# A change to a kernel

A Trainium2 kernel in raw Bass. Each change is traced through the code before it is run; then its result is given, and at the end why.

## The inputs

From the reference program:

~~~python
D_MODEL = 1024
BATCH = 1
SEQ = 512
DEPTH = 1
MEM_LEN = 256
ROPE_THETA = 10000.0
EPS = 1e-6
Q_BLOCK = 128
DSA_HEADS = 8
DSA_HEAD_DIM = 64
IDX_HEADS = 8
IDX_DIM = 64
TOPK_MAX = 256
MLA_HEADS = 8
MLA_NOPE = 64
MLA_ROPE = 32
MLA_QK = MLA_NOPE + MLA_ROPE
MLA_V = 64
MLA_Q_RANK = 256
MLA_KV_RANK = 128
MEM_HEADS = 4
MEM_HEAD_DIM = 64
N_GROUPS = 4
EXPERTS_PER_GROUP = 4
N_EXPERTS = N_GROUPS * EXPERTS_PER_GROUP
TOPK_IN_GROUP = 2
D_EXPERT = 256
DSA_WIDTH = DSA_HEADS * DSA_HEAD_DIM
MLA_WIDTH = MLA_HEADS * MLA_V
IN_SIZES = (DSA_WIDTH, DSA_HEAD_DIM, DSA_HEAD_DIM, IDX_HEADS * IDX_DIM, IDX_DIM, IDX_HEADS,
            MLA_Q_RANK, MLA_KV_RANK, MLA_ROPE, D_MODEL, D_MODEL)
IN_OFFSETS = tuple(int(v) for v in np.cumsum(IN_SIZES)[:-1])
N_IN = int(sum(IN_SIZES))
DEPTH_2 = 2
HEAD_DIM = 64
ROPE_DIM = HEAD_DIM // 4
ROPE_THETA_2 = 500000.0
FOX_HEADS = D_MODEL // (2 * HEAD_DIM)
NSA_HEADS = D_MODEL // (2 * HEAD_DIM)
NSA_KV_GROUPS = 2
CMP_BLOCK = 32
def setup_inputs(seed=0):
    out = dict(first_inputs(seed))
    for name, value in second_inputs(seed + 1).items():
        if name != "x":
            out[name + "_2"] = value
    return out
def setup_inputs(seed=0):
    import zlib
    import numpy as np
    out = dict(_drawn_inputs(seed))
    spreads = {}
    factors = {'dsa_q_norm_g': 8.0,
     'dsa_k_norm_g': 5.503,
     'mla_cq_norm_g': 7.129,
     'mla_ckv_norm_g': 7.236,
     'mla_q_norm_g': 8.0,
     'mla_k_norm_g': 7.876,
     'mem_x_norm_g': 5.473,
     'mem_q_norm_g': 7.843,
     'mem_k_norm_g': 8.0,
     'ev_cmp_pos_k_2': 200.0,
     'ev_cmp_pos_v_2': 78.064,
     'od_lambda_2': 8.0,
     'od_subln_g_2': 200.0,
     'moe_norm_g': 7.529,
     'moe_expert_bias': 8.0,
     'sandwich_g_2': 3.141,
     'mem_norm_g_2': 20.501}
    for name, (base, spread) in spreads.items():
        noise = np.random.default_rng([zlib.crc32(name.encode()), seed]).standard_normal(out[name].shape)
        drawn = base * np.exp(spread * noise) if base else spread * noise
        out[name] = __import__('jax').numpy.asarray(drawn.astype(out[name].dtype))
    for name, factor in factors.items():
        out[name] = (out[name] * factor).astype(out[name].dtype)
    return out
~~~

## The kernel

This version passes the check below. Parts that the changes do not touch are left out, as marked.

~~~python
import math
from collections import deque
from contextlib import ExitStack
import numpy as np
import concourse.bass as bass
import concourse.mybir as mybir
from concourse.alu_op_type import AluOpType as ALU
F32 = mybir.dt.float32
F32R = mybir.dt.float32r
I32 = mybir.dt.int32
ACT = mybir.ActivationFunctionType
AX = mybir.AxisListType.X
T = 512
# ... lines 14 to 18 left out
LOWEST = -3e38
LAM_INIT = 0.8 - 0.6 * math.exp(-0.3)
# ... lines 21 to 27 stand in the diff
NTA = 4
NTD = 2
# ... lines 30 to 94 left out
def shape_constants():
# ... lines 96 to 110 left out
    inv = np.zeros((128, 3), np.float32)
    inv[:, 0] = np.tile(f64, 4)
    f32 = freqs(10000.0, 16)
    inv[:, 1] = np.tile(f32, 8)
# ... lines 115 to 143 left out
class Plan:
# ... lines 145 to 160 left out
        self.at_raw, self.raw_before = rotation_of([RAW_X if r else RAW for r in self.routed])
        halves = [m for m in range(self.n_tiles) if self.split[m]]
        slots, before = rotation_of([HALVES_X if self.routed[m] else HALVES for m in halves])
        self.half = dict(zip(halves, slots))
        self.before = {m: None if b is None else halves[b] for m, b in zip(halves, before)}
# ... lines 166 to 172 left out
    def reachable(self, n, m):
        half, raw = self.before.get(n), self.raw_before[n]
# ... lines 175 to 178 left out
    users, slots, before = {}, [], []
# ... lines 180 to 185 left out
class Side:
    def __init__(self, name, plan, e, pools=()):
        self.name, self.plan, self.e = name, plan, e
# ... lines 189 to 192 left out
    def done(self, *key):
        if not key:
            self.steps += 1
            key = ("step", self.name, self.steps)
        name = f"{SAME.get(key[0], key[0])}_{self.name}"
        self.count[name] = self.count.get(name, 0) + 1
        self.plan.at[key] = (name, self.count[name])
        self.last = key
        return self.plan.sem(name), 1
    def landing(self, name, *key):
        self.count[name] = self.count.get(name, 0) + 16
        self.plan.at[key] = (name, self.count[name])
        self.last = key
        return self.plan.sem(name), 16
# ... lines 207 to 209 left out
    def wait_ge(self, *key):
        key = key or self.last
        if key not in self.plan.at:
            assert self.plan.dry, key
            return
        name, value = self.plan.at[key]
        if value > self.seen.get(name, 0):
            self.seen[name] = value
            self.e.wait_ge(self.plan.sem(name), value)
    def take(self, pool, *key):
        i, after = self.pools[pool].popleft()
        for k in after:
            self.wait_ge(*k)
        self.plan.slot[key] = i
# ... lines 224 to 238 left out
def bc(ap, n):
    return ap.unsqueeze(2).broadcast_to([ap.shape[0], ap.shape[1], n])
def by_tile(ap, n):
    return ap.rearrange("p (i m) -> p i m", i=n)
class Kernel:
    def __init__(self, nc, ctx, dram):
        self.nc, self.dram = nc, dram
        self.plan = Plan(nc, ctx)
# ... lines 247 to 255 left out
        self.raw = sb("raw", [128, RAW, 1024])
# ... lines 257 to 260 left out
            self.Y = own.enter_context(nc.sbuf_tensor("Y", [128, DC, T], F32))
            self.wr = own.enter_context(nc.sbuf_tensor("wr", [128, 2, 160], F32R))
# ... lines 263 to 269 stand in the diff
            self.rows = ob("rows", [128, NQ * ROW])
            self.Xb = ob("Xb", [128, 2, ROW])
            self.aT = ob("aT", [128, 2, 2, 2, 128], F32R)
            self.acts = ob("acts", [128, 2, 256])
            self.below = ob("below", [128, 128])
            self.identr = ob("identr", [128, 128], F32R)
        self.area = sb("area", [128, 24, T])
        self.S = sb("Sb", [128, 2, NQ, T])
# ... lines 278 to 289 left out
        self.stat = sb("stat", [128, NSA + NSD, 32])
# ... lines 291 to 298 left out
    def cs(self, name, j=0, n=None, rows=slice(0, 128)):
        a, w = CONST_AT[name]
# ... lines 301 to 306 stand in the diff
        return (self.wh[:, i, :], self.wl[:, i, :]) if i < HALVES else (self.wh_x[:, i - HALVES, :],
                                                                       self.wl_x[:, i - HALVES, :])
    def bank(self, *key):
        return self.banks[self.plan.slot.get(key, 0)]
# ... lines 311 to 314 left out
    def st_a(self, *key):
        return self.stat[:, self.plan.slot.get(key, 0), :]
    def st_d(self, *key):
        return self.stat[:, NSA + self.plan.slot.get(key, 0), :]
# ... lines 319 to 324 left out
def weights_sp(K, me):
    plan, at, group = K.plan, 0, {}
    for m in range(plan.n_tiles):
# ... lines 328 to 342 left out
            if g in group:
                src = K.dram["d_moe"][bass.ds(group[g], 1), n:n + 1, :, :].rearrange("a b p c -> (a b p) c")
# ... lines 345 to 351 stand in the diff
        split_to(K, me, K.plan.reach[K.plan.tile[key] if key else 0])
def split_to(K, me, last):
    plan = K.plan
    while me.next_split <= last:
        m = me.next_split
        me.next_split += 1
        if not plan.split[m]:
            continue
        raw, (hi, lo) = K.raw_tile(m), K.halves(m)
        if me.name == "act":
            me.wait_ge("raw", m)
            free_half(K, me, m)
            me.e.activation(hi, raw, ACT.Copy).then_inc(*me.done("wh", m))
        elif me.name == ("pool" if (m % 2 or m in plan.low_pool) and not plan.routed[m] else "dve"):
            me.wait_ge("raw", m)
            free_half(K, me, m)
            me.wait_ge("wh", m)
            me.e.tensor_tensor(lo, raw, hi.bitcast(F32), ALU.subtract).then_inc(*me.done("wl", m))
# ... lines 370 to 375 left out
    plan = K.plan
# ... lines 377 to 397 left out
def linear(K, me, key, name, layer, columns, src, m=128, n=T, row0=0, after=None, pool="ps", amid=None):
    bank = K.banks[me.take(pool, *key)]
    keep_warm(K, me, key, bank)
    for k, (hi, lo, ready) in enumerate(src):
# ... lines 402 to 406 left out
        if lo is None:
            me.wait_ge("raw", tile)
# ... lines 409 to 430 left out
def linear_group(K, me, specs, src, norm=None):
# ... lines 432 to 441 left out
        for bank, (key, name, layer, columns, m) in zip(banks, specs):
# ... lines 443 to 454 left out
        for bank, (b, end), (key, name, layer, columns, m) in zip(banks, blocks, specs):
# ... lines 456 to 465 left out
def column_sums(K, me, acc, sq, key, first, last, rows=128, ncol=T, nh=1):
# ... lines 467 to 472 left out
def summed_columns(acc, ncol=T, nh=1):
# ... lines 474 to 476 left out
def spread_root(K, me, key, s, inv, after, rows=128, ncol=T, nh=1):
    bank = K.banks[me.take("ps", *key)]
    keep_warm(K, me, key, bank)
    me.wait_ge(*inv)
    m = rows // nh
    for i in range(ncol // 128):
        if nh == 1:
            mm = turned_column(K, me, bank[0:m, 128 * i:128 * i + 128], s[:, i:i + 1])
            continue
        for g in range(nh):
            mm = me.e.matmul(bank[m * g:m * g + m, 128 * i:128 * i + 128],
                             s[:, nh * i + g:nh * i + g + 1].broadcast_to([128, m]), K.ident, start=True, stop=True)
# ... lines 489 to 500 stand in the diff
def squares_act(K, me, st, k, src, *ready):
# ... lines 502 to 520 left out
    order = summed_tiles(st)
# ... lines 522 to 534 left out
def root_act(K, me, st, acc, summed, width, ncol=T, nh=1):
# ... lines 536 to 538 left out
    me.e.activation(s, summed_columns(acc, ncol, nh), ACT.Sqrt, bias=K.eps, scale=1.0 / width).then_inc(*me.done("root", st))
    me.give("sa", ("stat", st), ("bc", st))
def root_dve(K, me, st, ncol=T, nh=1):
    s = K.st_a("stat", st)[:, 0:ncol // 128 * nh]
    me.wait_ge("root", st)
    me.e.reciprocal(s, s).then_inc(*me.done("inv", st))
def chunk_act(K, me, st, k, *ready):
# ... lines 546 to 552 left out
    me.e.activation(K.hh[:, k, :], x, ACT.Copy, scale=gain).then_inc(*me.done("hi", st, k))
# ... lines 554 to 562 left out
def norm_act(K, me, st):
    i = me.take("sa", "stat", st)
    me.wait_ge("ss", st)
    me.e.activation(K.stat[:, i, 0:NQ], summed_columns(K.ACC), ACT.Sqrt, bias=K.eps, scale=1.0 / D).then_inc(*me.done("root", st))
# ... lines 567 to 570 left out
def norm_root_dve(K, me, st):
# ... lines 572 to 574 left out
    me.e.reciprocal(K.rt[:, :], s).then_inc(*me.done("inv", st))
def norm_spread_dve(K, me, st):
    me.wait_ge("bc", st)
    me.e.tensor_copy(K.R[:, :], K.bank("bc", st)).then_inc(*me.done("R", st))
def hi_act(K, me, key, hi, src, *ready):
    for r in ready:
        me.wait_ge(*r)
    me.e.activation(hi, src, ACT.Copy).then_inc(*me.done("hi", *key))
# ... lines 583 to 586 left out
    bank = K.banks[me.take("ps", "rot", st, n)]
# ... lines 588 to 598 left out
def swap_act(K, me, st, n):
    i = me.take("ta", "swap", st, n)
    me.wait_ge("xh", st, n)
    for r in range(0, 128, 32):
        at = r + 32 if r % 64 == 0 else r - 32
        me.e.activation(K.ta[r:r + 32, i, :], K.tdn("xh", st, n)[at:at + 32, :], ACT.Copy).then_inc(*me.done("swap", st, n))
# ... lines 605 to 619 left out
def item(cols_, dst, rows=128, norm=None, rope=None, m=128, **kw):
    return dict(cols=cols_, dst=dst, rows=rows, norm=norm, rope=rope, m=m, **kw)
def heads_pe(K, me, st, weight, src, items, norm, group, done=False, values=None):
# ... lines 623 to 665 left out
def heads_act(K, me, st, items, norm, group, done=False, lag=2):
# ... lines 667 to 692 left out
def scaled_var_dve(K, me, st, acc, norm, width, nh=1):
# ... lines 694 to 704 left out
def scaled_root_act(K, me, st, nh=1, late=None):
# ... lines 706 to 710 left out
def late_scale_dve(K, me, st, late, nh):
    me.wait_ge("root", st)
    me.e.reciprocal(late[0].rearrange("p (g i) -> p i g", g=nh),
                    K.st_a("stat", st)[:, 0:NQ * nh].rearrange("p (i g) -> p i g", g=nh)).then_inc(*me.done("late", st))
# ... lines 715 to 717 left out
def queries_dve(K, me, st, items, norm):
    for n, it in enumerate(items):
        me.wait_ge("L", st, n)
        me.e.tensor_copy(it["dst"], K.bank("L", st, n)).then_inc(*me.done("xh", st, n))
# ... lines 722 to 724 left out
    me.e.reciprocal(K.rt[:, :], s).then_inc(*me.done("inv", norm))
# ... lines 726 to 729 left out
def heads_dve(K, me, st, items, norm, group, done=False, lag=2, hold=0):
# ... lines 731 to 734 left out
    for step in range(n_ + 3):
# ... lines 736 to 739 left out
        if 0 <= n < n_:
# ... lines 741 to 755 left out
            elif it["norm"]:
                me.wait_ge("rk", st, n)
# ... lines 758 to 771 left out
def heads_pool(K, me, st, items, lag=2):
# ... lines 773 to 780 left out
def values_turn_pe(K, me, st, items, n, ntile, pool="ps"):
    m = items[n]["m"]
    bank = K.banks[me.take(pool, "turn", st, n)]
# ... lines 784 to 786 left out
    tp.then_inc(*me.done("turn", st, n))
# ... lines 788 to 791 left out
def values_pe(K, me, st, items, ntile=NQ, ticks=0, held=0):
# ... lines 793 to 804 left out
def values_copy_act(K, me, st, items, n, ntile):
# ... lines 806 to 808 left out
    me.e.activation(K.ta[0:m, i, 0:128 * ntile], K.bank("L", st, n)[0:m, 0:128 * ntile], ACT.Copy).then_inc(
        *me.done("vc", st, n))
    me.give("ta", ("vc", st, n), ("turn", st, n))
def values_act(K, me, st, items, ntile=NQ, ticks=0, held=0):
    n_ = len(items)
    for step in range(n_ + 2):
# ... lines 815 to 818 left out
        if 0 <= n < n_ - held:
            values_copy_act(K, me, st, items, n, ntile)
def values_out_dve(K, me, st, items, n, ntile, norm=None):
    m = items[n]["m"]
    dst, src = items[n]["dst"], by_tile(K.bank("turn", st, n)[:, 0:m * ntile], ntile)
    me.wait_ge("turn", st, n)
    for k in items[n].get("war", ()):
        me.wait_ge(*k)
    if norm:
        me.wait_ge("inv", norm)
# ... lines 829 to 834 stand in the diff
        if step < n_:
            ahead(K, me, ("L", st, step))
            me.tick(ticks)
        n = step - 2
        if 0 <= n < n_ - 2 * held:
            values_out_dve(K, me, st, items, n, ntile, norm)
def values_pool(K, me, st, items, ticks=0):
# ... lines 842 to 945 left out
    bank = K.ACC
# ... lines 947 to 960 left out
    bank = K.banks[me.take("ps", "rb", a, p)]
# ... lines 962 to 972 left out
def attention_pool(K, me, a, items, ticks=0):
# ... lines 974 to 1057 left out
def attention_pe(K, me, a, items, ticks=0, held=None):
# ... lines 1059 to 1077 left out
def attention_act(K, me, a, items, first=(), pt_first=(), ticks=0, finish=None, held=None):
# ... lines 1079 to 1096 left out
def attention_dve(K, me, a, items, first=(), pt_first=(), ticks=0, values=None, finish=None, held=None):
    pairs = pairs_of(items)
    for step in range(len(pairs) + 2):
# ... lines 1100 to 1112 left out
        if step < len(pairs):
            max_dve(K, me, a, step, pairs[step][0], 1, first)
# ... lines 1115 to 1122 stand in the diff
            for h in range(2):
                turned_copy(K, me, a, p, pairs[p][0], h, pt_free(a, p, pt_first))
# ... lines 1125 to 1127 left out
def scales_act(K, me, a, p, it):
# ... lines 1129 to 1132 left out
    me.e.activation(whole_at(K, it), K.bank("rb", a, p), ACT.Copy).then_inc(*me.done("rbs", a, p))
# ... lines 1134 to 1146 left out
    K.o_last[c] = key
# ... lines 1148 to 1153 left out
def whole_out(K, me, st, at, ready, war):
    for c in range(4):
        if me.name == ("pool" if c % 2 else "dve"):
# ... lines 1157 to 1159 left out
            me.e.tensor_copy(K.area[:, at + c, :], K.O[:, c, :]).then_inc(*me.done("whole", st, c))
def halves_of(K, me, st, c, hi, lo, src, ready, war, eng):
    if me.name == "act":
# ... lines 1163 to 1165 left out
        me.e.activation(hi, src, ACT.Copy).then_inc(*me.done("hi", st, c))
# ... lines 1167 to 1176 left out
def angle_table(K, me, tb, j, pos, scratch, free, war=()):
# ... lines 1178 to 1181 left out
    if me.name == "dve":
# ... lines 1183 to 1187 left out
        me.e.tensor_scalar(ang, posf, K.cs("inv", j, 1), None, ALU.mult).then_inc(*me.done("ang", tb))
# ... lines 1189 to 1238 left out
ORDER = (0, 2, 1, 3)
# ... lines 1240 to 1246 left out
def head_sums(K, me, acc, sq, key, column, ones, first=False, last=False, rows=slice(0, 128)):
# ... lines 1248 to 1251 left out
def key_spread_pe(K, me, n):
    bank = K.banks[me.take("ps", "bc", "mlak", n)]
    inv, at = K.st_a("stat", "mlak"), n // 4 * 4 + ORDER.index(n % 4)
# ... lines 1255 to 1262 left out
    bank = K.banks[me.take("ps", "rot", "mlar", 0)]
# ... lines 1264 to 1299 left out
def square_of(K, me, key, src, summed, rows=slice(0, 128)):
# ... lines 1301 to 1303 left out
def heads_root_act(K, me, st, scale=1.0):
# ... lines 1305 to 1345 left out
    me.e.tensor_tensor(key, key, K.bank("bc", "mlak", n)[0:96, :], ALU.mult).then_inc(*me.done("keys", n))
# ... lines 1347 to 1411 left out
    K.early_gates = (2, 3, 5, 6, 8, 9, 11, 12, 14, 15)
    K.g_idx, K.g_lat, K.g_mla, K.g_ka, K.g_dsa = (2, 3), 5, (None, 6, None, 8, None, 9, None, 11), 12, (14, None, 15)
    K.gate_dve = (14, 15)
# ... lines 1415 to 1418 left out
    K.gate_home = {2: a[:, 16, :], 3: a[:, 17, :], 5: a[:, 18, :], 14: a[:, 0, :], 15: a[:, 1, :]}
    K.gate_war = {2: [], 3: [], 5: [], 14: [("end", "pe", "mla_att")], 15: [("end", "pe", "mla_att")]}
    K.i_idx = [item(cols(A_IW, A_IW + 8) + (None,) * 56 + cols(A_KPE, A_KPE + 32), a[0:96, 19, :], 96, m=96),
               item(cols(A_IK, A_IK + 64) * 2, a[:, 4, :], rope=0)]
    K.i_idx += [item(cols(A_IQ + 128 * c, A_IQ + 128 * c + 128), a[:, c, :], rope=0) for c in range(4)]
    late = K.mis[:, 160:192]
    K.i_qa = [item(cols(A_Q + 128 * c, A_Q + 128 * c + 128), a[:, 20 + c, :], norm=(2, 64, K.sm("g_q")), rope=0,
                   late=(late[:, 8 * c:8 * c + 8], 64 ** -0.5)) for c in range(4)]
# ... lines 1427 to 1431 left out
    K.late_mla, K.src_q, K.src_kv = late, src_q, src_kv
    K.q_head, K.k_head = ([a[:, n + h, :] for h in range(8)] for n in (0, 8))
    K.common = a[COMMON, 19, :]
    K.qr = [K.S[:, 0, 2 + r, :] for r in range(2)]
    K.c_kn = [cols(256 * c, 256 * c + 64) + cols(256 * c + 128, 256 * c + 192) for c in range(4)]
    K.c_qn = [cols(192 * c, 192 * c + 64) + cols(192 * c + 96, 192 * c + 160) for c in range(4)]
    K.c_qr = [sum((cols(96 * (4 * r + h) + 64, 96 * (4 * r + h) + 96) for h in ORDER), ()) for r in range(2)]
    vb = a[:, 16:20, :]
    K.i_vb = [dict(weight="mla_w_ukv", cols=cols(256 * c + 64, 256 * c + 128) + cols(256 * c + 192, 256 * c + 256),
                   src=src_kv, m=128, dst=vb[:, :, 128 * c:128 * c + 128],
                   war=[("kr", 7)] + [("spilled", m) for m in (2, 3, 5)]) for c in range(4)]
    K.i_mla_att = [causal(K.q_head[n][0:96, :], K.k_head[n][0:96, :], 96 ** -0.5, lambda j, n=n: vb[:, j, 64 * n:64 * n + 64],
                          [("qn", n // 2), ("tok", "mlar", 1 + n // 4), ("keys", n)], [("val", "vb", n // 2)], n // 2, K.tri,
                          war=[("end", "pe", "vb")], late=late[:, 8 * (n // 2):8 * (n // 2) + 8],
                          late_tok=[("late", "mlaq")]) for n in range(8)]
    war = [("end", "pe", "mla_att")]
    K.i_ka = [item(cols(A_K, A_K + 64) * 2, a[:, 4, :], norm=(2, 64, K.sm("g_k")), rope=0, war=war)]
    dv = a[:, 5, 0:256].rearrange("p (i m) -> p i m", i=NQ)
    K.i_dv = [dict(weight="w_in", cols=cols(A_V, A_V + 64), src=K.h("n0"), m=64, dst=dv, war=war)]
    def dsa_mask(i):
        return K.tri(0) if i == 0 else K.sel[:, i - 1, 0:128 * (i + 1)]
    K.i_dsa = []
# ... lines 1454 to 1475 left out
        dst = K.gate_home[m]
# ... lines 1477 to 1479 left out
        dst = K.ta[:, me.take("ta", "kept", m), :]
# ... lines 1481 to 1489 left out
    src = K.gate_home[m] if m in K.gate_home else K.tan("kept", m)
# ... lines 1491 to 1513 left out
def mixer_pe(K, me):
# ... lines 1515 to 1519 left out
    bank = K.banks[me.take("ps", "iw")]
# ... lines 1521 to 1553 left out
    me.beside = gates_pe(K, me, K.g_mla)
# ... lines 1555 to 1557 left out
    me.beside = gates_pe(K, me, K.g_dsa)
    attention_pe(K, me, "dsa", K.i_dsa, ticks=1)
    oa, ob = K.parts(0, 4, 4, "oa"), K.parts(8, 12, 4, "ob")
# ... lines 1561 to 1636 left out
    me.beside = gates_att_act(K, me, K.g_mla)
# ... lines 1638 to 1643 left out
    me.beside = gates_att_act(K, me, K.g_dsa)
# ... lines 1645 to 1649 left out
    me.beside = angle_table(K, me, 4, 2, None, later_scratch(K), (), [("end", "pe", "dsa")])
# ... lines 1651 to 1938 left out
def group_ahead(K, me, v, j):
    if v in K.group_after:
        ahead(K, me, ("group", j) + K.group_after[v])
# ... lines 1942 to 1955 left out
def add_normed_dve(K, me, v, gain_j, before, norm, side):
    if not side:
        group_ahead(K, me, v, 0)
    root_dve(K, me, ("y", v))
    for n in range(DC + 1):
        memory_ahead(K, me, side, n)
        if n < DC:
            y = K.Y[:, n, :]
            me.wait_ge("bc", ("y", v))
            me.wait_ge(*K.y_last(v, n))
            me.e.scalar_tensor_tensor(y, y, K.sm("sand", gain_j + n), K.bank("bc", ("y", v)), ALU.mult, ALU.mult).then_inc(
                *me.done("ys", v, n))
# ... lines 1968 to 1977 stand in the diff
        me.wait_ge(*before, n)
        me.e.tensor_tensor(K.xT[:, n, :], K.xT[:, n, :], K.Y[:, n, :], ALU.add).then_inc(*me.done("x", v, n))
def add_normed_pool(K, me, v, before, norm, side):
    if not side:
        group_ahead(K, me, v, 0)
    for n in range(DC + 3):
        memory_ahead(K, me, side, n)
        if n == 5 and not side:
            group_ahead(K, me, v, 1)
# ... lines 1987 to 1990 left out
def mem_tables(K):
# ... lines 1992 to 2014 left out
    def mem_values(s):
        m = K.mem[s]
        return [dict(weight=m["wv"], layer=m["layer"], cols=tuple(m["vcols"][128 * c:128 * c + 128]),
                     src=memory_halves(s), m=128, dst=K.vT[:, :, 128 * c:128 * c + 128]) for c in range(2)]
    K.mT, K.memory_halves, K.mem_values = mT, memory_halves, mem_values
def mem_load(K, me, s):
    for k in K.mem[s]["war"]:
        me.wait_ge(*k)
    me.e.dma_start(K.mT(s), K.dram[K.mem[s]["dram"]][:, :, :]).then_inc(*me.landing("memory", "memory", s))
def mem_piece(K, me, s, piece):
# ... lines 2025 to 2040 left out
    if piece == 2:
        if me.name == "pe":
            acc = K.banks[me.take("ps", "acc", s)]
# ... lines 2044 to 2061 stand in the diff
                me.e.scalar_tensor_tensor(mT[:, k, :], mT[:, k, :], K.sm(m["gain"], m["gj"] + k), K.tan("rk", s)[:, 0:256],
                                          ALU.mult, ALU.mult).then_inc(*me.done("mn", s, k))
# ... lines 2064 to 2081 left out
def mem_keys_act(K, me, s):
    for c in range(2):
        ahead(K, me, ("mk", s, c))
        if K.mem[s]["knorm"]:
# ... lines 2086 to 2091 left out
            me.wait_ge("bc", (s, c))
            me.e.activation(K.ta[:, i, 0:256], K.bank("bc", (s, c))[:, 0:256], ACT.Copy).then_inc(*me.done("rk", s, c))
            me.give("ta", ("rk", s, c), ("kT", s, c))
def mem_keys_dve(K, me, s):
    for c in range(2):
        if not K.mem[s]["whole"]:
            ahead(K, me, ("mk", s, c))
        if K.mem[s]["knorm"]:
            root_dve(K, me, (s, c), 256, 2)
            me.wait_ge("mk", s, c)
            me.wait_ge("rk", s, c)
            me.e.scalar_tensor_tensor(K.kT[:, c, :], K.bank("mk", s, c)[:, 0:256], K.sm("g_memk"),
                                      K.tan("rk", s, c)[:, 0:256], ALU.mult, ALU.mult).then_inc(*me.done("kT", s, c))
# ... lines 2105 to 2134 left out
def memory_act(K, me, s, norm):
    q, items = memory_tables(K, s, norm)
    if s == "mem0":
# ... lines 2138 to 2143 stand in the diff
def memory_dve(K, me, s, norm):
    q, items = memory_tables(K, s, norm)
# ... lines 2146 to 2149 left out
    attention_dve(K, me, ("matt", s), items, first=K.s_free[s], pt_first=K.p_free[s],
                  values=None if s == "mem0" else s)
# ... lines 2152 to 2230 left out
def route_act(K, me):
    i = me.take("ta", "across")
    me.wait_ge("route")
    me.e.activation(K.ta[0:20, i, :], K.bank("route")[0:20, :], ACT.Copy).then_inc(*me.done("route", "across"))
# ... lines 2235 to 2239 left out
def router_act(K, me):
    me.wait_ge("end", "pe", ("matt", "mem0"))
    me.e.activation(K.wr[:, 0, :], K.sm("w_router", 0, 160), ACT.Copy).then_inc(*me.done("route", "wrh"))
    me.e.activation(K.identr[:, :], K.ident, ACT.Copy).then_inc(*me.done("route", "identr"))
# ... lines 2244 to 2248 left out
def route_dve(K, me):
# ... lines 2250 to 2256 left out
    me.wait_ge("inv", "n2")
# ... lines 2258 to 2263 left out
    e.tensor_tensor(gd_, gl, bc(gmx, 4), ALU.subtract).then_inc(*go("route", "gdiff"))
    e.tensor_tensor(oh, gl, bc(gmx, 4), ALU.is_equal).then_inc(*go())
# ... lines 2266 to 2275 left out
def shares_dve(K, me):
# ... lines 2277 to 2284 left out
    rk = comb = mis[:, 400:464]
# ... lines 2286 to 2293 left out
    e.tensor_copy(rk, K.cs("rank")).then_inc(*go())
# ... lines 2295 to 2303 left out
    e.scalar_tensor_tensor(comb, rk, 1.5, aff, ALU.is_lt, ALU.mult).then_inc(*go())
    me.wait_ge()
    e.tensor_tensor(comb4, comb4, bc(mis[:, 128:144], 4), ALU.mult).then_inc(*go())
# ... lines 2307 to 2310 left out
    e.tensor_tensor(comb3, comb3, bc(pg, 16), ALU.mult).then_inc(*go())
    me.wait_ge()
    e.tensor_tensor(comb3, comb3, bc(den, 16), ALU.mult).then_inc(*go())
# ... lines 2314 to 2316 left out
def places_dve(K, me):
# ... lines 2318 to 2324 left out
    def picked(out, values):
        e.tensor_tensor(prod, oh, values, ALU.mult).then_inc(*go())
# ... lines 2327 to 2377 left out
def places_spread_pe(K, me, bank):
    me.wait_ge("xlo", NBLK - 1, 0)
    me.wait_ge("route", "places")
# ... lines 2381 to 2386 stand in the diff
    route_turn_pe(K, me)
    for i in range(NQ):
# ... lines 2389 to 2392 left out
    for i in range(NBANK):
        me.take("ps", "moe", i)
    def bank(i):
        return K.bank("moe", i)
# ... lines 2397 to 2446 left out
    def down(n):
        b, j = divmod(n, 4)
        me.wait_ge("thi", n)
        me.wait_ge("tlo", n)
        for c in range(2):
            m, (wh, wl) = moe_tile(K, me, b, 6 * j + 4 + c)
            hi, lo = K.aT[:, n % 2, 0, c, :], K.aT[:, n % 2, 1, c, :]
            for half in range(2):
                out, w = bank(3 + half), slice(512 * half, 512 * half + 512)
                if j == 0 and c == 0 and b:
                    me.wait_ge("yrow", b - 1, half)
                me.e.matmul(out, hi, wh[:, w], start=j == 0 and c == 0, stop=False)
                me.e.matmul(out, lo, wh[:, w], start=False, stop=False)
                mm = me.e.matmul(out, hi, wl[:, w], start=False, stop=j == 3 and c == 1)
            mm.then_inc(*me.done("wused", m))
        me.alias("dn", n)
# ... lines 2463 to 2467 left out
    def back_placed(k):
        me.wait_ge("yrow", NBLK - 1, k // 4)
# ... lines 2470 to 2474 left out
    end = 4 * NBLK - 1
    free = [("act", end - 1), ("act", end), ("tlo", end), ("yrow", NBLK - 1, 0), ("yrow", NBLK - 1, 1), ("placed",),
            ("xlo", NBLK - 1, 1)]
    first_block()
# ... lines 2479 to 2486 stand in the diff
            places_spread_pe(K, me, bank(5))
        if n == 4 * NBLK + 1:
            for i in (6, 0, 1, 5):
# ... lines 2490 to 2496 stand in the diff
    for k in range(2, DC + 2):
# ... lines 2498 to 2500 left out
    me.alias("end", "pe", "moe")
def moe_act(K, me):
    route_act(K, me)
    for i in range(NQ):
        for half in range(2):
            me.wait_ge("tokens", i, half)
            me.wait_ge("inv", "n2")
            me.e.activation(K.row[i][:, 512 * half:512 * half + 512], K.bank("tokens", i, half), ACT.Copy,
# ... lines 2509 to 2517 left out
    def block_high(b):
        for half in range(2):
# ... lines 2520 to 2522 left out
            me.e.activation(by_tile(K.XT[:, b % 2, 0, 4 * half:4 * half + 4, :].rearrange("p k m -> p (k m)"), 1)[:, 0, :],
                            K.bank("moe", 5 + half), ACT.Copy).then_inc(*me.done("xhi", b, half))
# ... lines 2525 to 2532 left out
    for n in range(4 * NBLK + 2):
        b, j = divmod(n, 4)
        if 1 <= n <= 4 * NBLK:
            m = n - 1
            i = me.take("ta", "silu", "moe", m)
            me.wait_ge("gu", m)
            me.e.activation(K.ta[:, i, 0:256], K.bank("moe", m % 2)[:, 0:256], ACT.Silu).then_inc(*me.done("silu", "moe", m))
            me.give("ta", ("silu", "moe", m), ("act", m))
        if n >= 6 and j == 2:
            store(b - 1)
        if n < 4 * NBLK:
            for kk in range(4):
# ... lines 2545 to 2554 stand in the diff
            if m >= 2:
                me.wait_ge("dn", m - 2)
            me.e.activation(K.aT[:, m % 2, 0, :, :].rearrange("p c m -> p (c m)"),
                            K.bank("moe", 2)[:, 256 * (m % 2):256 * (m % 2) + 256], ACT.Copy).then_inc(*me.done("thi", m))
        if n >= 2:
            for c in range(2):
                ahead(K, me, ("moe", (n - 2) // 4, 6 * ((n - 2) % 4) + 4 + c))
# ... lines 2562 to 2564 left out
    group_ahead(K, me, "x3", 0)
    for k in range(DC):
        chunk_act(K, me, "n3", k, ("x", "x3", k))
def last_row(K, me, half):
    hi, lo = (part[:, 512 * half:512 * half + 512] for part in K.last_rows)
    bank = K.bank("moe", 3 + half)
    if me.name == "act":
        me.wait_ge("dn", 4 * NBLK - 1)
        me.e.activation(hi, bank, ACT.Copy).then_inc(*me.done("lasthi", half))
    else:
        me.wait_ge("lasthi", half)
        me.e.tensor_tensor(lo, bank, hi.bitcast(F32), ALU.subtract).then_inc(*me.done("yrow", NBLK - 1, half))
def y_row(K, me, b, half):
# ... lines 2578 to 2580 left out
    dst, src = K.y_rows[b % 2][:, 512 * half:512 * half + 512], K.bank("moe", 3 + half)
    me.wait_ge("sorted", NQ - 1)
    if me.name == "act":
        me.e.activation(dst, src, ACT.Copy).then_inc(*me.done("yrow", b, half))
    else:
        me.e.tensor_copy(dst, src).then_inc(*me.done("yrow", b, half))
def moe_dve(K, me):
    route_dve(K, me)
# ... lines 2589 to 2595 stand in the diff
            me.e.tensor_copy(K.shares[b % 2], K.Xb[:, b % 2, D:D + 4]).then_inc(*me.done("share", b))
        else:
            me.wait_ge("xshare")
            me.e.tensor_copy(K.shares[0], K.bank("moe", 2)[:, 0:4]).then_inc(*me.done("share", 0))
        for half in range(2):
            me.wait_ge("xhi", b, half)
            hi, lo = (K.XT[:, b % 2, p, 4 * half:4 * half + 4, :].rearrange("p k m -> p (k m)") for p in range(2))
            me.e.tensor_tensor(lo, K.bank("moe", 5 + half), hi.bitcast(F32), ALU.subtract).then_inc(*me.done("xlo", b, half))
    block_low(0)
    for n in range(4 * NBLK + 2):
        b, j = divmod(n, 4)
        if 1 <= n <= 4 * NBLK:
            m = n - 1
            share = K.shares[m // 4 % 2][:, m % 4:m % 4 + 1]
            me.wait_ge("silu", "moe", m)
# ... lines 2611 to 2613 left out
            me.e.scalar_tensor_tensor(K.acts[:, m % 2, :], K.tan("silu", "moe", m)[:, 0:256], share,
                                      K.bank("moe", m % 2)[:, 256:512], ALU.mult, ALU.mult).then_inc(*me.done("act", m))
# ... lines 2616 to 2623 stand in the diff
            me.wait_ge("thi", m)
            me.e.tensor_tensor(lo, K.bank("moe", 2)[:, 256 * (m % 2):256 * (m % 2) + 256], hi.bitcast(F32),
                               ALU.subtract).then_inc(*me.done("tlo", m))
        if n >= 2:
            for c in range(2):
                ahead(K, me, ("moe", (n - 2) // 4, 6 * ((n - 2) % 4) + 4 + c))
        if n == 4 * NBLK:
            me.wait_ge("spread")
            me.wait_ge("gu", n - 1)
            me.e.tensor_scalar(K.place_last, K.bank("moe", 5), K.cs("lastrow"), None, ALU.is_equal).then_inc(*me.done("placed"))
# ... lines 2634 to 2643 left out
def moe_pool(K, me):
    me.wait_ge("route", "places")
    me.wait_ge("route", "shares")
    me.wait_ge("zeros", NBLK - 1)
    for i in range(NQ):
        for half in range(2):
            me.wait_ge("row", i, half)
        me.e.indirect_dma_start(K.dram["d_xs"][:, :], bass.IndirectOffsetOnAxis(ap=K.dest[:, i:i + 1], axis=0), K.row[i],
                                None).then_inc(*me.landing("sorted", "sorted", i))
# ... lines 2653 to 2887 left out
def compressed_side(K, me):
# ... lines 2889 to 2903 left out
    for s in range(2):
        hs = a[0:2 * NCMP, 18, 256 * s:256 * s + 128]
        u = a[0:2 * NCMP, 18, 256 * s + 128:256 * s + 256]
        for l0 in range(0, 32, 8):
# ... lines 2908 to 2929 left out
            if me.name == "dve" and l0 == 24:
                me.wait_ge("hid", s)
                e.tensor_copy(hs, K.bank("hid", s)[0:2 * NCMP, 0:128]).then_inc(*me.done("cmp", "hs", s))
# ... lines 2933 to 2943 left out
    for s in range(2):
# ... lines 2945 to 2947 left out
        if me.name == "dve":
# ... lines 2949 to 2956 left out
            e.tensor_copy(ht, K.bank("hidt", s)[:, 0:2 * NCMP]).then_inc(*me.done("cmp", "hb", s))
        if me.name == "pe":
# ... lines 2959 to 2961 left out
            e.transpose(bank[:, 0:2 * NCMP], hs, K.ident[0:2 * NCMP, 0:2 * NCMP]).then_inc(*me.done("hidt", s))
# ... lines 2963 to 2967 left out
    for g in range(2):
# ... lines 2969 to 2980 left out
        if me.name == "dve":
            me.wait_ge("cmp", "kcmm", g)
            e.tensor_copy(kcm[rows, :], K.bank("cmp", "kcm", g)[rows, 0:NCMP]).then_inc(*me.done("cmp", "kcm", g))
            me.wait_ge("cmp", "vcmm", g)
            e.tensor_copy(vcm[:, 64 * g:64 * g + 64], K.bank("cmp", "vcm", g)[0:NCMP, 0:64]).then_inc(*me.done("cmp", "vcm", g))
# ... lines 2986 to 2988 left out
    for half in range(2):
# ... lines 2990 to 3003 left out
        if me.name == "dve":
# ... lines 3005 to 3016 left out
            e.tensor_tensor(P3, P3, bc(mx, NCMP), ALU.subtract).then_inc(*me.done("cmp", "d", half))
# ... lines 3018 to 3022 left out
    for half in range(2):
        P3 = a[:, 18 + half, 0:W].rearrange("p (a k) -> p a k", k=NCMP)
        if me.name == "dve":
# ... lines 3026 to 3037 left out
            e.tensor_tensor(P3, P3, bc(rs, NCMP), ALU.mult).then_inc(*me.done("cmp", "n", half))
# ... lines 3039 to 3041 left out
    for half in range(2):
        for m in range(4):
            if me.name == "pe":
                bank = K.banks[me.take("ps", "cmp", "t", half, m)]
                me.wait_ge("cmp", "n", half)
                for i in range(NQ):
                    o = NCMP * (4 * m + i)
# ... lines 3049 to 3059 stand in the diff
            bank = K.banks[me.take("ps", "cmp", "o", c)]
            me.wait_ge("cmp", "vcm", 0)
            me.wait_ge("cmp", "vcm", 1)
            for g in range(2):
                me.wait_ge("cmp", "c", g, c)
                mm = e.matmul(bank[64 * g:64 * g + 64, :], vcm[:, 64 * g:64 * g + 64], a[0:NCMP, 10 + 4 * g + c, :],
# ... lines 3066 to 3128 left out
def even_pool(K, me):
    heads_pool(K, me, "fqk", K.i_fqk)
    values_pool(K, me, "fv", K.i_fv)
    for p in range(4):
# ... lines 3133 to 3136 left out
        else:
            me.wait_ge("end", "pe", "moe")
        me.e.tensor_scalar(K.area[:, 15 + p % 2, :], K.CR, K.cs("pick", p, 1), None, ALU.mult).then_inc(
# ... lines 3140 to 3636 left out
~~~

## The check

Each version is built for the chip and then run in the instruction-level simulator with its race detector on. The run must end, and the outputs must be finite and agree with the reference within bounds. A version can fail by a data race, a semaphore race, a deadlock, NaN or inf, wrong values, a read of memory that it has not written, or a refusal by the build. The simulator fills memory that was never written with NaN and refuses most reads of bytes that still belong to an earlier tile.

## Change 1, to the kernel above

~~~diff
--- before.py
+++ after.py
@@ -21,7 +21,8 @@
 NCMP = 31
 RAW = 4
 HALVES = 3
-RAW_X = 8
+RAW_O = 8
+RAW_X = 16
 HALVES_X = 5
 NBLK = 7
 ROW = D + 4
@@ -263,7 +264,7 @@
         with ExitStack() as own:
             def ob(name, shape, dt=F32):
                 return own.enter_context(nc.sbuf_tensor(name, shape, dt))
-            self.raw_x = ob("raw_x", [128, RAW_X - RAW, 1024])
+            self.raw_x = ob("raw_x", [128, RAW_O - RAW, 1024])
             self.wh_x = ob("wh_x", [128, HALVES_X - HALVES, 1024], F32R)
             self.wl_x = ob("wl_x", [128, HALVES_X - HALVES, 1024], F32R)
             self.XT = ob("XT", [128, 2, 2, DC, 128], F32R)
@@ -301,6 +302,8 @@
         return self.const[rows, a + j:a + j + (w - j if n is None else n)]
     def raw_tile(self, m):
         i = self.plan.at_raw[m]
+        if i >= RAW_O:
+            return self.area[:, 2 * (i - RAW_O):2 * (i - RAW_O) + 2, :].rearrange("p a b -> p (a b)")
         return self.raw[:, i, :] if i < RAW else self.raw_x[:, i - RAW, :]
     def halves(self, m):
         i = self.plan.half.get(m, 0)
@@ -345,7 +348,8 @@
         else:
             src = K.dram["d_w"][at, :, :]
             at += 1
-        me.e.dma_start(K.raw_tile(m), src).then_inc(*me.landing(f"raw{plan.at_raw[m]}", "raw", m))
+        i = plan.at_raw[m]
+        me.e.dma_start(K.raw_tile(m), src).then_inc(*me.landing(f"raw{i}" if i < RAW_O else f"x{i - RAW_O}", "raw", m))
         yield
 def ahead(K, me, key=None):
     if key in K.plan.tile or key is None:
@@ -489,12 +493,12 @@
     mm.then_inc(*me.done(*key))
     me.give("ps", key, *after)
 LAST_ADDED = {"n0": 3, "n1": 6, "n2": 6, "n3": 6, "n5": 5, "n6": 6, "n8": 5, ("y", "x4"): 6, ("y", "x7"): 6,
-              ("y", ("ffn", 0)): 6, ("y", ("ffn", 1)): 6, ("y", "x5"): 5, ("y", "x8"): 5, "n4": 3, "n7": 3}
+              ("y", ("ffn", 0)): 5, ("y", ("ffn", 1)): 5, ("y", "x5"): 5, ("y", "x8"): 5, "n4": 3, "n7": 3}
 def summed_tiles(st):
     if LAST_ADDED[st] == 3:
         return [0, 4, 5, 6, 7]
     if LAST_ADDED[st] == 5:
-        return [6, 7, 0]
+        return [6, 0, 7] if st[0] == "y" and st[1][0] == "ffn" else [6, 7, 0]
     return [7, 0] if st in ("n3", "n6") else [0, 7]
 def tile_sum(st, k):
     return ("ss", st) if k == summed_tiles(st)[-1] else ("ssk", st, k)
@@ -829,6 +833,11 @@
         me.e.tensor_tensor(dst, src, bc(K.rt[:, :], m), ALU.mult).then_inc(*me.done("val", st, n))
     else:
         me.e.tensor_copy(dst, src).then_inc(*me.done("val", st, n))
+def values_out_act(K, me, st, items, n, ntile):
+    m = items[n]["m"]
+    me.wait_ge("turn", st, n)
+    me.e.activation(items[n]["dst"], by_tile(K.bank("turn", st, n)[:, 0:m * ntile], ntile), ACT.Copy).then_inc(
+        *me.done("val", st, n))
 def values_dve(K, me, st, items, ntile=NQ, ticks=0, norm=None, held=0):
     n_ = len(items)
     for step in range(n_ + 2):
@@ -1115,8 +1124,6 @@
         if held and step < 2:
             values_out_dve(K, me, *held, len(held[1]) - 2 + step, NQ, "n3")
         if values and step == 0:
-            for n in range(2):
-                values_out_dve(K, me, ("mv", values), K.mem_values(values), n, 2)
             ahead(K, me, ("L", ("mq", values), 1))
         me.tick(ticks)
         if 0 <= p < len(pairs) and K.second[a]:
@@ -1968,10 +1975,12 @@
             add_x(K, me, v, n, before)
         if side and n == 4:
             mem_keys_dve(K, me, side)
-        if n == 5 and not side:
+        if n == 5 and not side and v != ("ffn", 0):
             group_ahead(K, me, v, 1)
         if n and norm:
             chunk_dve(K, me, norm, n - 1, ("x", v, n - 1))
+    if v == ("ffn", 0):
+        group_ahead(K, me, v, 1)
 def add_x(K, me, v, n, before):
     if me.name == ("pool" if n % 2 else "dve"):
         me.wait_ge("ys", v, n)
@@ -2044,18 +2053,21 @@
             me.wait_ge("sqma", s, DC - 1)
             column_sums(K, me, acc, K.tan("sqm", s, 0), ("ss", s), True, True, ncol=256)
             me.give("ps", ("acc", s), ("root", s))
-            spread_root(K, me, ("bc", s), K.st_a("stat", s), ("inv", s), [("rk", s)], ncol=256)
         if me.name == "act":
             me.give("ta", ("sqm", s, 0), ("ss", s))
             root_act(K, me, s, K.bank("acc", s), ("ss", s), D, 256)
+        if me.name == "dve":
+            root_dve(K, me, s, 256)
+    if piece == 3:
+        if me.name == "pe":
+            spread_root(K, me, ("bc", s), K.st_a("stat", s), ("inv", s), [("rk", s)], ncol=256)
+        if me.name == "act":
             i = me.take("ta", "rk", s)
             me.wait_ge("bc", s)
             me.e.activation(K.ta[:, i, 0:256], K.bank("bc", s)[:, 0:256], ACT.Copy).then_inc(*me.done("rk", s))
             me.give("ta", ("rk", s), ("mn", s, DC - 1))
-        if me.name == "dve":
-            root_dve(K, me, s, 256)
-    if piece in (3, 4):
-        for k in range(4 * (piece - 3), 4 * (piece - 3) + 4):
+    if piece in (4, 5):
+        for k in range(4 * (piece - 4), 4 * (piece - 4) + 4):
             hi, lo, _ = K.memory_halves(s)[k]
             if me.name == "dve":
                 me.wait_ge("rk", s)
@@ -2138,6 +2150,8 @@
         heads_act(K, me, ("mq", s), q, norm, 2, True)
     else:
         queries_act(K, me, ("mq", s), q, norm)
+        for n in range(2):
+            values_out_act(K, me, ("mv", s), K.mem_values(s), n, 2)
     attention_act(K, me, ("matt", s), items, first=K.s_free[s], pt_first=K.p_free[s])
     parts_of(K, me, ("om", s), 2, 20, lambda c: K.O[:, c, :], [("out", ("matt", s), c) for c in range(2)],
              [("end", "pe", ("matt", s))])
@@ -2381,6 +2395,8 @@
     for i in range(NQ):
         mm = turned_column(K, me, bank[:, 128 * i:128 * i + 128], K.places[:, i:i + 1])
     mm.then_inc(*me.done("spread"))
+def turn_at(n):
+    return 2 if n < 4 else 1
 def moe_pe(K, me):
     route_pe(K, me, "n2")
     last_squares_pe(K, me, "n2")
@@ -2479,8 +2495,10 @@
     for n in range(4 * NBLK + 2):
         if n < 4 * NBLK:
             gate_up(n)
-        if n % 4 == 1 and n // 4 + 1 < NBLK:
+        if n % 4 == turn_at(n) and n // 4 + 1 < NBLK:
             turn_block(n // 4 + 1)
+        if n == 4 * NBLK:
+            down(n - 2)
         if 1 <= n <= 4 * NBLK:
             turn_act(n - 1)
         if n == 4 * NBLK - 3:
@@ -2490,7 +2508,7 @@
                 me.give("ps", ("moe", i), free[i])
             for k in range(2):
                 back_turned(k)
-        if n >= 2:
+        if n >= 2 and n != 4 * NBLK:
             down(n - 2)
     for i in (2, 3, 4):
         me.give("ps", ("moe", i), free[i])
@@ -2545,10 +2563,13 @@
                 ahead(K, me, ("moe", b, 6 * j + kk))
         if n == 0:
             load_block(1)
-        if j == 1 and b + 1 < NBLK:
+        if j == turn_at(n) and b + 1 < NBLK:
             block_high(b + 1)
         if j == 2 and b + 2 < NBLK:
             load_block(b + 2)
+        if n == 4 * NBLK:
+            for c in range(2):
+                ahead(K, me, ("moe", (n - 2) // 4, 6 * ((n - 2) % 4) + 4 + c))
         if 1 <= n <= 4 * NBLK:
             m = n - 1
             me.wait_ge("aturn", m)
@@ -2589,7 +2610,7 @@
     places_dve(K, me)
     shares_dve(K, me)
     groups_dve(K, me)
-    ahead(K, me, ("moe", 0, 0))
+    split_to(K, me, K.plan.tile["moe", 0, 2])
     def block_low(b):
         if b:
             me.wait_ge("block", b)
@@ -2616,8 +2637,11 @@
         if n < 4 * NBLK:
             for kk in range(4):
                 ahead(K, me, ("moe", b, 6 * j + kk))
-        if j == 1 and b + 1 < NBLK:
+        if j == turn_at(n) and b + 1 < NBLK:
             block_low(b + 1)
+        if n == 4 * NBLK:
+            for c in range(2):
+                ahead(K, me, ("moe", (n - 2) // 4, 6 * ((n - 2) % 4) + 4 + c))
         if 1 <= n <= 4 * NBLK:
             m = n - 1
             hi, lo = (K.aT[:, m % 2, p, :, :].rearrange("p c m -> p (c m)") for p in range(2))
@@ -3049,11 +3073,14 @@
                     tp = e.transpose(bank[0:NCMP, 128 * i:128 * i + 128], a[:, 18 + half, o:o + NCMP], K.ident)
                 tp.then_inc(*me.done("cmp", "t", half, m))
                 me.give("ps", ("cmp", "t", half, m), ("cmp", "c", half, m))
-            if me.name == "act":
+            if me.name == ("dve" if m in (1, 2) else "act"):
                 me.wait_ge("cmp", "t", half, m)
                 me.wait_ge("cmp", "hb", 1)
-                e.activation(a[0:NCMP, 10 + 4 * half + m, :], K.bank("cmp", "t", half, m)[0:NCMP, :], ACT.Copy).then_inc(
-                    *me.done("cmp", "c", half, m))
+                dst, src = a[0:NCMP, 10 + 4 * half + m, :], K.bank("cmp", "t", half, m)[0:NCMP, :]
+                if me.name == "dve":
+                    e.tensor_copy(dst, src).then_inc(*me.done("cmp", "c", half, m))
+                else:
+                    e.activation(dst, src, ACT.Copy).then_inc(*me.done("cmp", "c", half, m))
             yield
     for c in range(4):
         if me.name == "pe":
~~~

### Trace

1. The diff, in order:
- Constants: `RAW_O = 8` is new and `RAW_X` goes 8 to 16. `raw_x` keeps 4 tiles.
- `raw_tile`: slots 8 to 15 map to `area` tiles 0 to 15, two per slot.
- `weights_sp`: landings of these slots use semaphores `x0` to `x7`.
- `LAST_ADDED` and `summed_tiles`: the two ffn norms go from 6 to 5, with order [6, 0, 7].
- `values_out_act` is new. The DVE copies of memory values are removed and ACT gets them in `memory_act`.
- `add_normed_dve`: for ("ffn", 0) the second `group_ahead` moves behind the loop.
- `mem_piece`: the spread moves to piece 3 and the chunks to pieces 4 and 5.
- MoE: `turn_at` shifts the first turn to n = 2. `down(26)` moves ahead of `turn_act(27)` at n = 28. The first DVE split runs to tile ("moe", 0, 2).
- `cmp`: transposed copies m = 1, 2 move to DVE, same banks and destinations.

2. Shape and bounds of the new raw slots. Slot 8 gives `area[:, 0:2, :]`, slot 11 gives 6:8, slot 15 gives 14:16. `area` is [128, 24, 512], so two tiles are contiguous, 1024 floats per partition, matching [128, 1024]. The view merges free dimensions only, so partitions stay in dim 0. No SBUF is added, since `raw_x` is sized by `RAW_O`. `raw_tile` tests `i >= RAW_O` before the others, so `raw_x` is indexed 0 to 3.

3. Do the DMAs into `area` overwrite live data? Only routed tiles rotate over 16 slots. Where `g in group`, their source is `d_moe[bass.ds(group[g], 1), ...]`, which needs a group number derived from routing. Routing uses the n2 norm, and `router_act` waits on ("end", "pe", ("matt", "mem0")). The mixer's `q_head` and `k_head` in the low tiles feed attention before n2. The exact wait for the first routed load and the content of `later_scratch` are left out. At the far end, one branch of `even_pool` waits on ("end", "pe", "moe") before writing tile 15 or 16; that alias follows PE's weight uses, which follow the splits that read raw. Nothing printed in the MoE touches `area` 0 to 15: rows are in `rows`, blocks in `Xb`. No conflict is visible.

4. Semaphore names. `landing` keys on the bare name, while `done` makes `x_dve` or `x_pool` for key "x", so no clash with these. Whether bare `x0` to `x7` serve other loads is left out. Where the same Side owns both, `self.count[name]` continues by 16 and the waits stay cumulative; a slot is reloaded only after its previous tile's readers, through `raw_before`. The Trainium skill (DMA page) asks for one semaphore per in-flight slot, and each slot has its own.

5. Square sums. `st[0] == "y" and st[1][0] == "ffn"` is true for ("y", ("ffn", 0)). For ("y", "x5"), `st[1][0]` is "x"; for "n5", `st[0]` is "n". `tile_sum` takes the last of the list, 7, as ("ss", st). Tiles 6, 0 and 7 are three contributions, 0 holding the sum of 0 to 5, as the old [6, 7, 0] did. `squares_act` reads the order from the same function. Consistent.

6. Memory values on ACT. DVE did them only with `values` set, that is for s other than "mem0"; the ACT copies sit in the `else` of the "mem0" test. Each key ("val", ("mv", s), n) therefore has one producer. The source is 128 x 256 floats of one bank seen as [128, 2, 128]; the destination `vT[:, :, 128c:128c+128]` matches. The dicts have no `war`, so no wait is dropped. Older PE reads of `vT` precede the turn; the Trainium skill (TensorE page) states matmuls complete in program order, so the wait on ("turn", ...) covers them. Could ACT block before its own attention work? That needs PE to issue the turn behind work needing attention exponentials. The PE placement is left out; the printed lines show no such edge.

7. The late `group_ahead` for ffn 0. Could Pool wait for a raw tile whose slot DVE has not freed, while DVE waits for Pool's x7? Pool splits group 1 at n = 5. The slot's former tile is m-4, while `HALVES` = 3 limits one reach to about three tiles, so m-4 falls in an earlier call. The cycle does not form on the numbers shown.

8. `mem_piece`. Piece 2 now ends with `root_act` and `root_dve`. Piece 3: PE's `spread_root` waits on ("inv", s), then ACT copies to `rk`. Piece 4 handles k = 0..3 and piece 5 handles k = 4..7. Is piece 5 called? The callers are left out and unchanged; a caller indexing by loop step reaches 5. If none did, ("mn", s, 7) would have no producer. This stays the largest open dependence.

9. MoE turn. `turn_at(2)` = 2, `turn_at(5)` = 1, `turn_at(25)` = 1, though 25//4+1 = 7 is not below 7. PE n = 2: gate_up(2), turn_block(1), turn_act(1), down(0). ACT n = 2: silu(1), `block_high(1)`, load_block(2), thi(1). DVE n = 2: act(1), `block_low(1)`, tlo(1). All agree. Block 1 is first needed by gate_up(4), and `shares[1]` by m = 4 at n = 5. n = 1 does no turn on any engine, and no block is skipped or doubled.

10. The end, n = 28. PE: down(26), then turn_act(27). down(26) waits thi(26) and tlo(26), produced at n = 27. Its tiles (6, 16) and (6, 17) are split by ACT before it waits on aturn(27), and by DVE before it waits on thi(27); both added `ahead` calls stand first. The later identical calls do nothing because `next_split` has passed. At n = 29 down(27) follows as before. `n != 4 * NBLK` prevents a second down(26). Bank 3+half accumulates j = 2 before j = 3, unchanged.

11. `split_to(K, me, K.plan.tile["moe", 0, 2])`. The key has the form of `ahead(("moe", b, 6*j+kk))`. `Plan` computes `at_raw` from `routed`; the tiles look known before DVE's pass. Tiles 0 to 2 need three of five half slots, so none waits on tile 0's use; `block_low(0)` is reached.

12. `cmp` copies. DVE handles m = 1, 2 after its normalisation loop has issued ("n", 0) and ("n", 1). PE's transpose waits on "n", DVE waits on "t", and consumers wait by key, now `cmp_dve`. VectorE may read PSUM and write fp32 SBUF, as the Trainium skill (PSUM page) gives. Rows 0:31 match. The wait on ("cmp", "hb", 1) is kept for the destinations, and follows the last weighted sums.

13. Weighing: the MoE reorder, value move and copies close on printed lines. The riskiest new access is the weight DMA into `area` 0 to 15; where `g in group`, the routed source index orders it after routing, and ("end", "pe", "moe") orders a later writer. Left-out lines keep a deadlock or build assertion over piece 5, and a race in `area`, possible but unshown. The forecast is a pass.

Verdict before the run: it passes the check (chance of passing: 68 in 100).

### Result

The version failed with a data race.

~~~text
RaceCondition: Single-core race (core 0)
WRITE(area) without proper synchronization with prior op WRITE(raw_x) that updates s_raw4 to 16, but this WRITE only waited on s_raw4 >= 0. Both are SDMA packets (numbered per (queue, engine) ring, over the whole run, in the order their producers registered them): prior is packets on HWDGE queue of SP (qSPDynamicHW) engines 0,1,2,3,4,5,6,7,8,9,10,11,12,13,14,15 (#69 on engine 0); current is packets on HWDGE queue of SP (qSPDynamicHW) engines 0,1,2,3,4,5,6,7,8,9,10,11,12,13,14,15 (#73 on engine 0): same ring (engine 0), but no packet from #69 up to (not including) #73 carries DMB or WB, and a b [cut]
Prior Instruction I-22189 :  SP DMACopy wait:S[s_rb_pe]>=10 out=[dt.float32@raw_x_set:[[4096, 128], [1, 1024]]] in=[dt.float32@d_moe_set:[[1024, 128], [1, 1024]]] queue=qSPDynamicHW mode=Copy oob_is_err=True cce_op=AluOpType.bypass single_packet=False ant_dge_precooked=True  update:S[s_raw4]+=16
Current Instruction I-22193 :  SP DMACopy out=[dt.float32@area_set:[[12288, 128], [1, 1024]]] in=[dt.float32@d_moe_set+786432:[[1024, 128], [1, 1024]]] queue=qSPDynamicHW mode=Copy oob_is_err=True cce_op=AluOpType.bypass single_packet=False ant_dge_precooked=True  update:S[s_x0]+=16
~~~

## Trying a fix

The current write I-22193 (`s_x0`, into `area`) has no wait, and shares bytes with the earlier write I-22189 (`s_raw4`, into `raw_x`). The end of the message's first paragraph is cut. `raw_x` is allocated under `own`, whose block closes before `area` is allocated, so `area` reuses its space. Both outputs carry no offset: slot 8, `area[:, 0:2, :]`, is slot 4. By size, `raw_x` covers 4096 floats (tiles 0 to 7), then `wh_x` and `wl_x` 2048 each (likely tiles 8 to 15). Slots 8 to 15 would thus overlie live buffers, and the rotation orders each slot only against itself. `RAW_X = 16` set this off. Waits would only serialise shared bytes; the rotation must hold distinct storage, and eight slots have it. No printed line offers spare bytes.

~~~diff
--- before.py
+++ after.py
@@ -23,5 +23,5 @@
 HALVES = 3
 RAW_O = 8
-RAW_X = 16
+RAW_X = RAW_O
 HALVES_X = 5
 NBLK = 7
~~~

With eight slots, `at_raw` stays below `RAW_O`, so no weight load enters `area`, and `raw_before` again orders every reuse of a raw slot. Space and semaphores do not grow. Tiles 0 to 2 of the early split fit eight slots. The other reorderings remain. The main risk is a hidden deadlock: `mem_keys_dve` still stands at `n == 4`, while the last memory chunks moved to piece 5, whose callers are not printed. A pass is somewhat likelier than not. Chance of passing: 66 in 100.

The patched version passed the check.

The run confirms that eight slots remove the race and that the rest of the change passes together; no hunk was tested alone, and nothing was run on a chip. The patch cures the fault and gives up the eight extra slots. The branch for `i >= RAW_O` and the `x` names stay as dead code to remove. The forecast's "no weight load enters `area`" holds for the name only: `raw_x` shares its bytes. The feared deadlock did not appear. The try's "must hold distinct storage" is too strict: a load into shared bytes is also safe if it waits for the last use of every tile on them. The lines that wait by `raw_before` are left out, so its ordering of each reuse is not shown here.

## Why change 1 failed

Slots 8 to 11 name the bytes of slots 4 to 7, and the rotation orders reuse by slot number only. Before the change `at_raw` stayed below eight, each slot had its own bytes, and `raw_before` ordered every reuse.

A chip could meet the fault too. A later DMA's write is not ordered after an earlier one's, even on one ring. Landing in order, it could still replace expert weights before both halves are split (not run).

The trace in hindsight. Step 3 went wrong: "Nothing printed in the MoE touches `area` 0 to 15". It looked for the name `area` and assumed that different names mean different bytes. The indentation of the `ob(...)` lines, followed by `self.area = sb(...)` outside the `with`, shows the overlay.

Step 4's "a slot is reloaded only after its previous tile's readers" holds per slot number, not per byte, so "each slot has its own" semaphore kept the counts apart but did not order the shared bytes.

Step 2 checked the view's shape and `raw_x`'s indices, but never asked what shares those bytes. Step 13 named the right access, yet closed it with routing order and ("end", "pe", "moe"). The latter orders uses after the MoE, and neither orders loads within it.

Step 8's open dependence on piece 5 was not the fault: the patched version keeps those `mem_piece` lines and passes, though their callers are not printed.

To carry over. When a change places new slots in an existing buffer, check from the allocation scopes which other buffers own the same bytes, and add up their sizes. A rotation that counts slot numbers does not order two slots that alias.
